# A change to a kernel

A Trainium2 kernel in raw Bass. Each change is traced through the code before it is run; then its result is given, and at the end why.

## The inputs

From the reference program:

~~~python
D_MODEL = 1024
BATCH = 1
SEQ = 1024
DEPTH = 1
DEC_BATCH = 8
DEC_SEQ = 8
PAST_LEN = 8192
PAGE_SIZE = 128
W_LRU = D_MODEL
LRU_BLOCKS = 8
LRU_BW = W_LRU // LRU_BLOCKS
CONV_W = 4
RG_C = 8.0
GLA_HEADS = 4
GLA_DK = (D_MODEL // 2) // GLA_HEADS
GLA_DV = D_MODEL // GLA_HEADS
GATE_RANK = 16
GATE_NORM = 16.0
CHUNK = 64
IN_SIZES = [W_LRU, W_LRU, GLA_HEADS * GLA_DK, GLA_HEADS * GLA_DK,
            GLA_HEADS * GLA_DV, GLA_HEADS * GLA_DV, GATE_RANK, 2 * D_MODEL]
N_IN = sum(IN_SIZES)
IN_SPLITS = [int(s) for s in np.cumsum(IN_SIZES)[:-1]]
EPS = 1e-6
kernel_name = "hawk_gla_parallel_gated_step"
_drawn_inputs = setup_inputs
def setup_inputs(seed: int = 0) -> dict:
    key = jax.random.key(seed)
    ks = jax.random.split(key, 24)
    nrm = lambda k_, shape, s: jax.random.normal(k_, shape, jnp.float32) * s
    u = jax.random.uniform(ks[9], (DEPTH, W_LRU), jnp.float32, 0.9, 0.999)
    s = u ** (1.0 / RG_C)
    lam = jnp.log(s) - jnp.log1p(-s)
    return {
        "x_prompt": nrm(ks[0], (BATCH, SEQ, D_MODEL), 1.0),
        "x_sample": nrm(ks[1], (DEC_BATCH, DEC_SEQ, D_MODEL), 1.0),
        "state_lru_h": nrm(ks[2], (DEPTH, DEC_BATCH, W_LRU), 0.5),
        "state_lru_conv": nrm(ks[3], (DEPTH, DEC_BATCH, CONV_W - 1, W_LRU), 1.0),
        "state_gla": nrm(ks[4], (DEPTH, DEC_BATCH, GLA_HEADS, GLA_DK, GLA_DV), 0.5),
        "norm_g": 1.0 + nrm(ks[5], (DEPTH, D_MODEL), 0.01),
        "w_in": nrm(ks[6], (DEPTH, D_MODEL, N_IN), D_MODEL ** -0.5),
        "conv_w": nrm(ks[7], (DEPTH, CONV_W, W_LRU), CONV_W ** -0.5),
        "conv_b": nrm(ks[8], (DEPTH, W_LRU), 0.01),
        "w_r": nrm(ks[10], (DEPTH, LRU_BLOCKS, LRU_BW, LRU_BW), LRU_BW ** -0.5),
        "b_r": nrm(ks[11], (DEPTH, W_LRU), 0.01),
        "w_i": nrm(ks[12], (DEPTH, LRU_BLOCKS, LRU_BW, LRU_BW), LRU_BW ** -0.5),
        "b_i": nrm(ks[13], (DEPTH, W_LRU), 0.01),
        "lam": lam,
        "w_a2": nrm(ks[14], (DEPTH, GATE_RANK, GLA_HEADS * GLA_DK), GATE_RANK ** -0.5),
        "b_a": nrm(ks[15], (DEPTH, GLA_HEADS * GLA_DK), 0.01),
        "gla_norm_g": 1.0 + nrm(ks[16], (DEPTH, GLA_HEADS * GLA_DV), 0.01),
        "w_lru_o": nrm(ks[17], (DEPTH, W_LRU, D_MODEL), W_LRU ** -0.5),
        "w_gla_o": nrm(ks[18], (DEPTH, GLA_HEADS * GLA_DV, D_MODEL), (GLA_HEADS * GLA_DV) ** -0.5),
        "b_merge": nrm(ks[19], (DEPTH, 2 * D_MODEL), 0.01),
        "w_out": nrm(ks[20], (DEPTH, D_MODEL, D_MODEL), D_MODEL ** -0.5),
        "final_norm_g": 1.0 + nrm(ks[21], (D_MODEL,), 0.01),
    }
def setup_inputs(seed=0):
    import zlib
    import numpy as np
    out = dict(_drawn_inputs(seed))
    spreads = {}
    factors = {'norm_g': 3.746,
     'b_r': 38.698,
     'b_i': 26.418,
     'b_a': 24.294,
     'gla_norm_g': 46.607,
     'b_merge': 28.717,
     'final_norm_g': 30.141,
     'conv_b': 3.263}
    for name, (base, spread) in spreads.items():
        noise = np.random.default_rng([zlib.crc32(name.encode()), seed]).standard_normal(out[name].shape)
        drawn = base * np.exp(spread * noise) if base else spread * noise
        out[name] = __import__('jax').numpy.asarray(drawn.astype(out[name].dtype))
    for name, factor in factors.items():
        out[name] = (out[name] * factor).astype(out[name].dtype)
    return out
~~~

## The kernel

This version passes the check below. Parts that the changes do not touch are left out, as marked.

~~~python
import concourse.bass as bass
from concourse import mybir
from contextlib import ExitStack
F32 = mybir.dt.float32
F32R = mybir.dt.float32r
BF16 = mybir.dt.bfloat16
U32 = mybir.dt.uint32
U16 = mybir.dt.uint16
ALU = mybir.AluOpType
ACT = mybir.ActivationFunctionType
P = 128
D = 1024
KT = D // P
SEQ = 1024
NSEQ, SLEN = 8, 8
STOK = NSEQ * SLEN
NTOK = SEQ + STOK
PIECE = 364
PIECES = 3
TOK = PIECE * PIECES
CONV = 4
HIST = CONV - 1
# ... lines 23 to 28 left out
NCHUNK = SEQ // CHUNK
TTILES = NCHUNK + 1
# ... lines 31 to 36 left out
COL_X, COL_Z, COL_Q, COL_K, COL_V, COL_ZG = 0, D, 2 * D, 2 * D + 512, 3 * D, 4 * D
COL_A = 5 * D
COL_GA = COL_A + RANK
COL_GB = COL_GA + D
N_IN = COL_GB + D
R_CONVW, R_CONVB, R_BR, R_BI, R_LAM, R_GN, R_BM, R_BA = 0, 4, 5, 6, 7, 8, 9, 11
R_H0, R_CS = 12, 20
NROW = R_CS + NSEQ * HIST
# ... lines 45 to 66 left out
def build(nc, t, out):
    ctx = ExitStack()
    with ctx:
        base = -(-nc.sbuf_base // 32) * 32
        def at(name, shape, dt, offset):
            return nc.alloc_sbuf_tensor_at(name, shape, dt, offset=base + offset)
        TILE = TOK * 4
# ... lines 74 to 80 left out
        xn = at("xn", [P, 2, KT, TOK], F32R, o_xn)
        raw = at("raw", [P, 2, KT, P], F32, o_raw)
        whi = at("whi", [P, 2, KT, P], F32R, o_hi)
        wlo = at("wlo", [P, 2, KT, P], F32R, o_lo)
        keep = at("keep", [P, KT, TOK], F32, o_keep)
        a = [o_const]
        def take(name, shape, dt, size):
            h = at(name, shape, dt, a[0])
            a[0] += -(-size // 32) * 32
            return h
        ident = take("ident", [P, P], F32, P * 4)
        vec = take("vec", [P, KT, NROW], F32, KT * NROW * 4)
# ... lines 93 to 95 left out
        rstd = take("rstd", [P, 32], F32, 128)
        o_glaconst = a[0]
        ones = take("ones", [P, P], F32, P * 4)
        notfirst = take("notfirst", [P, TOK], BF16, TOK * 2)
# ... lines 100 to 105 left out
        alo = take("alo", [3 * A2, TOK], F32R, TILE)
        tails = at("tails", [P, KT, NTAIL], F32, o_alo)
        o_last = o_alo + -(-(PIECES - 1) * PIECE * 4 // 32) * 32
        aw = at("aw", [P, KT, A2], F32R, o_last)
        araw = at("araw", [P, KT, RANK], F32, o_alo + KT * NTAIL * 4)
        assert KT * NTAIL * 4 + KT * RANK * 4 <= o_last - o_alo and o_last + KT * A2 * 4 <= o_alo + TILE
        o_work = a[0]
        w = [o_work]
        def work(name, shape, dt, size):
            h = at(name, shape, dt, w[0])
# ... lines 116 to 118 left out
        xc = work("xc", [P, TOK], F32, TILE)
        late = at("late", [P, 2, TOK], F32, w[0])
        xcs = work("xcs", [P, 2, TOK], F32R, 2 * TILE)
        tr = work("tr", [P, TOK], F32, TILE)
        ti = work("ti", [P, TOK], F32, TILE)
        dec = work("dec", [P, TOK], F32, TILE)
        wt = work("wt", [P, TOK], F32, TILE)
        tz = work("tz", [P, TOK], F32, TILE)
        sz = work("sz", [P, TOK], F32, TILE)
        hh = work("hh", [P, TOK], F32, TILE)
        fix = work("fix", [P, NSEQ], F32, NSEQ * 4)
        graw = work("graw", [P, 2, P], F32, 2 * P * 4)
        ghi = work("ghi", [P, 2, P], F32R, 2 * P * 4)
        glo = work("glo", [P, 2, P], F32R, 2 * P * 4)
        xt = at("xt", [P, TTILES, D], F32, o_work)
# ... lines 134 to 139 stand in the diff
        qb = work("qb", [P, TOK], F32, TILE)
        kb = work("kb", [P, TOK], F32, TILE)
        gb = work("gb", [P, TOK], F32, TILE)
        skey = at("skey", [P, P], F32R, w[0])
        svhi = at("svhi", [P, DV], F32R, w[0] + P * 4)
        svlo = at("svlo", [P, DV], F32R, w[0] + (P + DV) * 4)
        dd = work("dd", [P, TOK], F32, TILE)
        qk = work("qk", [P, 2, TOK], F32, 2 * TILE)
        qks = work("qks", [P, len(SLEVELS), STOK], F32, len(SLEVELS) * STOK * 4)
        vT = work("vT", [P, TOK], F32, TILE)
        vv = work("vv", [P, TTILES, DV], F32, TTILES * DV * 4)
        att = work("att", [P, TTILES, P], F32, TTILES * P * 4)
        skeys = at("skeys", [P, NSEQ, P], F32R, w[0])
        kt = work("kt", [P, TOK], F32, TILE)
        kT = work("kT", [P, TTILES, P], F32, TTILES * P * 4)
# ... lines 155 to 157 left out
        assert w[0] <= nc.sbuf_usable_end - base and o_work + 2 * KT * TILE <= nc.sbuf_usable_end - base
        assert NTAIL * KT * 4 <= TILE
        oo = [gb, kb]
        inv = qk[:, 1, :]
        ring = [dd, kt]
        wos = at("wos", [P, 2, KT, D], F32R, o_xn)
        woraw = at("woraw", [P, D], F32, o_xn + 2 * KT * D * 4)
        mal = at("mal", [P, 2, NTOK], F32, o_glaconst)
        assert o_glaconst + 2 * NTOK * 4 <= o_work
        w[0] = o_work
        ms = (whi, wlo)
        xr = work("xr", [P, 2, D], F32, 2 * D * 4)
        yy = work("yy", [P, 2, D], F32, 2 * D * 4)
        fng = work("fng", [P, D], F32, D * 4)
        junk1 = work("junk1", [P, D], F32, D * 4)
        ylo = work("ylo", [STOK, D], F32, D * 4)
# ... lines 174 to 179 stand in the diff
            return ps[:, b + j, 0:columns(j).stop - columns(j).start]
        def slot3(b):
            return ps[:, b:b + PIECES, 0:PIECE]
        def p3(ap):
            return ap.rearrange("p (a b) -> p a b", a=PIECES)
        scratch = nc.dram_tensor("branch_a", (KT, P, TOK), F32, kind="Internal").ap()
# ... lines 186 to 192 stand in the diff
            "r_done", "i_done", "r_tanh", "i_tanh", "a_ok", "t_ok", "i_x", "a_sq", "w_ok", "m_ok", "u_ok",
            "fix_step", "h_ok", "hz_ok", "h_tail", "tails_T", "tails_ok", "tails_out",
            "act_hi", "act_lo", "ga_done", "ma_ok", "ma_out",
            "dve_passed", "pe_passed", "sp_passed", "act_passed",
            "alo_in", "alo_hi", "alo_lo", "alo_mm", "alo_first", "alo_ok", "wa2_in", "wa2_hi", "wa2_lo", "att_zero", "c_full", "c_act", "c_dve",
            "g_abs", "g_exp", "g_ln", "g_ok", "b_ok", "q_ok", "k_ok", "lev_d", "lev_e", "lev_qk", "vT_ok",
            "kt_d", "kt_e", "kt_ok", "qb_e", "qb_ok", "dlast_ok", "st_ok", "ktm_ok", "att_step", "st0_in", "st_out", "st0_out",
            "smp_hi", "smp_lo", "smask_ok", "o_sq", "sq_sum", "n_rstd", "zg_tanh", "zg_silu", "o_norm", "og0_ok", "og1_ok",
            "gb_tanh0", "gb_tanh1", "wo_in", "wo_hi", "wo_lo", "mal_in0", "mal_in1", "yb_part", "merged0", "merged1",
            "fng_in", "m_hi", "m_lo", "y_mm", "y_res", "y_sq", "y_rms", "y_rstd", "y_ok", "y_out0", "y_out1",
            "ylo_ok", "ylo_add", "yh_mm", "yh_res", "yh_sq", "yh_sum", "yh_rms",
        )}
        s_x = [sem(f"x_in{n}") for n in range(4)]
        s_raw = [sem(f"raw_in{n}") for n in range(2)]
        s_xr = [sem(f"xr_in{n}") for n in range(2)]
# ... lines 208 to 229 left out
        w_in = t["w_in"][0].rearrange("(k p) n -> p k n", p=P)
# ... lines 231 to 239 left out
        SAMPLE, LAST = 1, TTILES - 1
        def store_y(sp, n):
            dst, r0, nr = y_rows[ORDER[n]]
            if n == LAST:
                for e in range(2):
                    sp.wait_ge(s["y_ok"], n + 1 + e)
                    sp.dma_start(dst[r0:r0 + nr, e * 512:(e + 1) * 512], yy[0:nr, n % 2, e * 512:(e + 1) * 512]).then_inc(y_out[n % 2], 16)
                return
            sp.wait_ge(s["y_ok"], n + 1)
            sp.dma_start(dst[r0:r0 + nr, :], yy[0:nr, n % 2, :]).then_inc(y_out[n % 2], 16)
        block = ctx.enter_context(nc.Block())
        @block.sync
        def _(sp):
            def load_x(n):
                src, r0, nr = x_rows[n]
# ... lines 255 to 263 stand in the diff
            row(R_CONVW, t["conv_w"][0])
            for r, name in ((R_CONVB, "conv_b"), (R_BR, "b_r"), (R_BI, "b_i"), (R_LAM, "lam"), (R_GN, "gla_norm_g"), (R_BA, "b_a")):
                row(r, t[name])
            row(R_BM, t["b_merge"].rearrange("o (r d) -> (o r) d", r=2))
            row(R_H0, t["state_lru_h"][0])
# ... lines 269 to 275 stand in the diff
            def load(n, slot, src):
                sp.wait_ge(s["lo_ok"], n - 1)
                sp.sem_inc(s["sp_passed"], 1)
                sp.dma_start(raw[:, slot], src).then_inc(s_raw[slot], 16)
            def load_gates(i):
                sp.dma_start(graw[:, 0], t["w_r"][0][i]).then_inc(s["g_in"], 16)
                sp.dma_start(graw[:, 1], t["w_i"][0][i]).then_inc(s["g_in"], 16)
            sp.wait_ge(s["x_T"], TTILES)
            load_gates(0)
            sp.dma_start(araw[:, :, :], w_in[:, :, COL_A:COL_A + RANK]).then_inc(s["alo_in"], 16)
            with sp.Fori(1, KT) as i:
                load(2 * i, 0, w_in[:, :, bass.ds(i * P + COL_X, P)])
                load(2 * i + 1, 1, w_in[:, :, bass.ds(i * P + COL_Z, P)])
                sp.wait_ge(s["g_lo"], i)
                load_gates(i)
            for i in range(2):
                load(N_MIXA + i, i, w_in[:, :, COL_GA + i * P:COL_GA + (i + 1) * P])
            with sp.Fori(0, KT - 2) as i:
                load(2 * i + N_MIXA + 2, 0, w_in[:, :, bass.ds(i * P + (COL_GA + 2 * P), P)])
# ... lines 295 to 297 left out
            with sp.Fori(0, HEADS) as h:
                for j, (col, step) in enumerate(((COL_Q, P), (COL_K, P), (COL_V, DV), (COL_V + P, DV), (COL_ZG, DV), (COL_ZG + P, DV))):
                    load(6 * h + (N_GLA + j), (N_GLA + j) % 2, w_in[:, :, bass.ds(h * step + col, P)])
# ... lines 301 to 305 left out
            with sp.Fori(0, KT // 2) as i:
                for j in range(2):
                    load(2 * i + (N_GB + j), (N_GB + j) % 2, w_in[:, :, bass.ds(i * 2 * P + (COL_GB + j * P), P)])
            sp.wait_ge(s["ma_out"], 16 * KT)
            with sp.Fori(0, KT // 2) as i:
                for j in range(2):
# ... lines 312 to 316 left out
                    sp.dma_start(mal[:, j, :], scratch[2 * i + j][:, 0:NTOK]).then_inc(mal_in[j], 16)
            sp.wait_ge(s["job_done"], N_YB + KT)
            sp.dma_start(fng[:, :], t["final_norm_g"].rearrange("(o d) -> o d", o=1).to_broadcast([P, D])).then_inc(s["fng_in"], 16)
            for n in range(TTILES):
# ... lines 321 to 326 left out
            store_y(sp, TTILES - 1)
# ... lines 328 to 331 left out
        def _(pool):
            n = [0]
            def step(ins):
                n[0] += 1
                ins.then_inc(s["pool_step"], 1)
                pool.wait_ge(s["pool_step"], n[0])
            for name in STARTS_AT_ONE:
                pool.sem_inc(s[name], 1)
            step(pool.memset(ident[:, :], 0.0))
            pool.affine_select(out=ident[:, :], in_=ident[:, :], compare_op=ALU.not_equal, fill=1.0, base=0,
                               pattern=[[-1, P]], channel_multiplier=1).then_inc(s["ident_ok"], 1)
            def lo(i, c):
                pool.wait_ge(s["hi_ok"], 2 * i + (c + 1))
                pool.tensor_tensor(wlo[:, c % 2], raw[:, c % 2], whi[:, c % 2].bitcast(F32), ALU.subtract).then_inc(s["lo_ok"], 1)
# ... lines 346 to 368 left out
            step(pool.memset(notfirst[:, SEQ:NTOK].rearrange("p (n c) -> p n c", c=SLEN)[:, :, 0:1], 0.0))
            pool.memset(notfirst[:, NTOK:TOK], 0.0).then_inc(s["masks_ok"], 1)
            lo(1, 1)
            with pool.Fori(2, (N_YB + KT) // 2) as i:
                lo(i, 0)
                lo(i, 1)
        @block.tensor
        def _(pe):
            def split_product(dst, wh, wl, mh, ml, first, last):
                pe.matmul(dst, wh, mh, start=first, stop=False)
                pe.matmul(dst, wh, ml, start=False, stop=False)
                return pe.matmul(dst, wl, mh, start=False, stop=last)
            def piece(c, b, mov, j, ks=range(KT)):
                for k in ks:
                    cols = columns(j)
# ... lines 384 to 389 stand in the diff
                    ins = piece(c, b, mov, j)
                ins.then_inc(s["job_done"], 1)
            def x_transpose(n):
                nr = x_rows[n][2]
                pair = ps[:, bankX[n % 2], :]
                pe.wait_ge(s["x_scaled"], n + 1)
                if n >= 2:
                    pe.wait_ge(s["x_lo"], n - 1)
                for k in range(KT):
                    ins = pe.transpose(pair[:, k // 4, (k % 4) * P:(k % 4) * P + nr], xt[0:nr, n, k * P:(k + 1) * P],
                                       ident[0:nr, 0:nr])
                ins.then_inc(s["x_T"], 1)
# ... lines 402 to 432 stand in the diff
            pe.wait_ge(s["pad_ok"], 2)
            pe.wait_ge(s["vec_ok"], 1)
            piece(0, bankA, xn, 2).then_inc(s["job_done"], 1)
            piece(1, bankB, xn, 2).then_inc(s["job_done"], 1)
            def gate_pair(i, evacuated, gates):
                pe.wait_ge(s["xc_lo"], i + 1)
                pe.wait_ge(s["g_lo"], i + 1)
                for g in gates:
                    b = (bankA, bankB)[g]
                    if g == 0:
                        pe.wait_ge(s["x_evac"], evacuated)
                        pe.wait_ge(s["r_tanh"], i + ONE)
                    else:
                        pe.wait_ge(s["z_silu"], i + (ONE + 1))
                    for j in range(PIECES):
                        cols = columns(j)
                        ins = split_product(part_of(b, j), ghi[:, g, :], glo[:, g, :], xcs[:, 0, cols], xcs[:, 1, cols],
                                            True, True)
                    ins.then_inc(s["r_done"] if g == 0 else s["i_done"], 1)
            with pe.Fori(0, KT - 1) as i:
                pe.wait_ge(s["x_evac"], i + 1)
                pe.wait_ge(s["r_tanh"], i + ONE)
                job(i, N_LRU + 2, bankA, xn)
                gate_pair(i, i + 2, (1, 0))
                pe.wait_ge(s["i_tanh"], i + (ONE + 1))
                job(i, N_LRU + 3, bankB, xn)
            gate_pair(KT - 1, KT, (0, 1))
            pe.wait_ge(s["r_tanh"], KT + ONE)
            job(0, N_MIXA, bankA, xn)
            pe.wait_ge(s["i_tanh"], KT + ONE)
            job(0, N_MIXA + 1, bankB, xn)
            pe.wait_ge(s["ga_done"], 1)
            job(0, N_MIXA + 2, bankA, xn)
            pe.wait_ge(s["ga_done"], 2)
            with pe.Fori(0, KT - 3) as i:
                pe.wait_ge(s["ma_ok"], i + ONE)
                pe.wait_ge(s["lo_ok"], 2 * i + (N_MIXA + 4))
                for k in range(KT):
                    pe.wait_ge(s["act_lo"], k + 1)
                    piece(N_MIXA + 3, bankB, act_s, 0, range(k, k + 1))
                piece(N_MIXA + 3, bankB, act_s, 1)
                piece(N_MIXA + 3, bankB, act_s, 2).then_inc(s["job_done"], 1)
                pe.wait_ge(s["ga_done"], i + 3)
                job(i, N_MIXA + 4, bankA, xn)
# ... lines 477 to 483 left out
            for k in range(KT):
                ins = pe.transpose(ps[0:NTAIL, 6 + k // 4, (k % 4) * P:(k % 4 + 1) * P], tails[:, k, :], ident[:, :])
# ... lines 486 to 488 left out
            for j in range(PIECES):
                for k in range(KT):
                    for r in range(2):
                        ins = pe.matmul(ps[0:2 * RANK, bankA + j, 0:PIECE], aw[:, k, :], xn[:, r, k, j * PIECE:(j + 1) * PIECE],
                                        start=(k == 0 and r == 0), stop=(k == KT - 1 and r == 1))
                ins.then_inc(s["alo_mm"], 1)
            pe.wait_ge(s["masks_ok"], 1)
            pe.wait_ge(s["alo_ok"], 2)
            pe.wait_ge(s["lo_ok"], N_GLA + 1)
            piece(N_GLA, bankA, xn, 0)
            piece(N_GLA, bankA, xn, 1)
            pe.wait_ge(s["alo_ok"], PIECES)
            piece(N_GLA, bankA, xn, 2).then_inc(s["job_done"], 1)
            pe.wait_ge(s["tails_ok"], 2)
            pe.wait_ge(s["ma_ok"], KT + ONE)
            with pe.Fori(0, HEADS) as h:
# ... lines 505 to 507 left out
                def gate(j):
                    def emit(b):
                        return pe.matmul(ps[:, b, 0:PIECE], wa2[:, :], alo[:, j * PIECE:(j + 1) * PIECE], start=True, stop=True)
                    c_step(f"g{j}", emit)
                def diagonal(n):
                    def emit(b):
                        for c in range(4):
                            cols = slice((4 * n + c) * P, (4 * n + c + 1) * P)
                            ins = pe.matmul(ps[:, b, c * P:(c + 1) * P], kb[:, cols], qb[:, cols], start=True, stop=True)
# ... lines 517 to 526 left out
                def turn(n):
                    def emit(b):
                        for i in range(2):
                            ins = pe.transpose(ps[:, b, i * P:(i + 1) * P], att[:, 4 * n + 2 * i + 1, :], ident[:, :])
                        return ins
                    c_step(f"att{n}", emit)
                def sample_levels(b):
                    for l, m in enumerate(SLEVELS):
                        pe.matmul(ps[0:STOK, b, 32 * l:32 * l + 32], qks[:, l, :], half(qks[:, l, :], m, 1), start=True, stop=True)
                    return pe.matmul(ps[0:STOK, b, 128:128 + STOK], kb[:, SEQ:NTOK], qb[:, SEQ:NTOK], start=True, stop=True)
                def transposes(prefix, src, groups):
                    for name in groups:
                        g = "abc".index(name)
                        def emit(b):
                            if g == 2:
                                pe.sem_inc(s["pe_passed"], 1)
                            for n in range(4 * g, min(4 * g + 4, TTILES)):
                                nr = P if n < NCHUNK else STOK
                                ins = pe.transpose(ps[0:nr, b, (n % 4) * P:(n % 4 + 1) * P], src[:, n * P:n * P + nr], ident[:, :])
# ... lines 546 to 563 left out
                def part(c, b, j, ks=range(KT)):
                    ins = piece(N_GLA + c, b, xn, j, ks)
# ... lines 566 to 589 left out
                def mean_square(j):
                    def emit(b):
                        return pe.matmul(ps[:, b, 0:PIECE], ones[:, :], qk[:, 0, j * PIECE:(j + 1) * PIECE], start=True, stop=True)
                    c_step(f"nrm{j}", emit)
                def start_job(c):
                    pe.wait_ge(s["lo_ok"], 6 * h + (N_GLA + c + 1))
# ... lines 596 to 682 left out
            job(0, N_GB + 1, bankB, xn)
            with pe.Fori(1, KT // 2) as i:
                for j, b in ((0, bankA), (1, bankB)):
                    pe.wait_ge(gb_tanh[j], i + ONE)
                    job(i, N_GB + j, b, xn)
# ... lines 688 to 695 left out
            def out_part(slot, e, ks):
                b = (bankA, bankB)[slot]
                for k in ks:
                    ins = split_product(ps[:, b + e, :], ms[0][:, slot, k, :], ms[1][:, slot, k, :],
# ... lines 700 to 719 left out
            out_part(0, 1, (KT - 1,)).then_inc(s["y_mm"], 1)
            pe.wait_ge(merged[1], KT // 2 + ONE)
            sample_tile()
            with pe.Fori(1, NCHUNK // 2) as i:
                for slot in range(2):
                    pe.wait_ge(s["y_res"], 2 * i + (slot - 1))
                    out_tile(2 * i + slot, slot)
            pe.wait_ge(s["y_res"], NCHUNK - 1)
            pe.wait_ge(s["m_lo"], LAST + 2)
            for e in range(2):
                out_part(0, e, range(KT)).then_inc(s["yh_mm"], 1)
        @block.scalar
        def _(act):
            def hi(i, c):
                act.wait_ge(s_raw[c % 2], 16 * i + 16 * (c // 2 + 1))
# ... lines 735 to 741 stand in the diff
                nr = x_rows[n][2]
                act.wait_ge(s_x[n % 4], 16 * (n // 4 + 1))
                act.activation(junk0[0:nr, :], xt[0:nr, n, :], ACT.Square, accum_out=ssum[0:nr, n:n + 1]).then_inc(s["x_sq"], 1)
                act.wait_ge(s["x_sq"], n + 1)
                act.wait_ge(s["eps_ok"], 1)
                act.activation(rstd[0:nr, n:n + 1], ssum[0:nr, n:n + 1], ACT.Sqrt, scale=1.0 / D, bias=ssum[0:nr, 31:32]).then_inc(s["x_rms"], 1)
            def x_hi(n):
                nr = x_rows[n][2]
                act.wait_ge(s["x_T"], n + 1)
                act.activation(xn[:, 0, :, n * P:n * P + nr].rearrange("p (a c) n -> p a c n", a=2),
                               ps[:, bankX[n % 2], :].rearrange("p a (c n) -> p a c n", n=P)[:, :, :, 0:nr],
# ... lines 753 to 765 stand in the diff
            act.wait_ge(s["tiny_ok"], 1)
            act.activation(tiny[:, 0, :], tiny[:, 0, :], ACT.Exp, scale=-1.0).then_inc(s["tiny_ok"], 1)
            act.wait_ge(s["x_T"], TTILES)
            act.wait_ge(s["x_lo"], TTILES)
            def evacuate_x(i):
                act.wait_ge(s["x_tail"], i + ONE)
                act.activation(xbuf[:, HIST:HIST + 2 * PIECE].rearrange("p (a b) -> p a b", a=2), ps[:, bankA:bankA + 2, 0:PIECE], ACT.Copy)
                act.activation(xbuf[:, HIST + 2 * PIECE:XS], ps[:, bankA + 2, 0:SEQ - 2 * PIECE], ACT.Copy)
                act.activation(xbuf[:, XS:XW].rearrange("p (q n) -> p q n", q=NSEQ)[:, :, HIST:HIST + SLEN],
                               ps[:, bankA + 2, SEQ - 2 * PIECE:NTOK - 2 * PIECE].rearrange("p (q n) -> p q n", q=NSEQ),
                               ACT.Copy).then_inc(s["x_evac"], 1)
            def gate_hi(i):
                act.wait_ge(s["g_in"], 32 * (i + 1))
                act.activation(ghi[:, :, :], graw[:, :, :], ACT.Copy).then_inc(s["g_hi"], 1)
            def conv_hi(i):
                act.wait_ge(s["conv_step"], 8 * (i + 1))
                act.activation(xcs[:, 0, :], xc[:, :], ACT.Copy).then_inc(s["xc_hi"], 1)
# ... lines 783 to 786 left out
            def i_gate_tanh(i, dst):
                act.wait_ge(s["dvec_ok"], 1)
# ... lines 789 to 804 left out
            hi(0, 2)
# ... lines 806 to 808 left out
            hi(0, 3)
            conv_hi(0)
            def act_step(i):
# ... lines 812 to 815 left out
                hi(i, 4)
# ... lines 817 to 819 left out
            with act.Fori(0, KT - 2) as i:
# ... lines 821 to 823 left out
                hi(i, 5)
# ... lines 825 to 828 left out
            hi(KT - 2, 5)
# ... lines 830 to 833 left out
            act.activation(aw[:, :, 0:RANK], araw[:, :, :], ACT.Copy).then_inc(s["alo_hi"], 1)
            hi(0, N_MIXA + 2)
# ... lines 836 to 844 left out
            for k in range(3):
                act.activation(act_s[:, 0, k, :], keep[:, k, :], ACT.Copy).then_inc(s["act_hi"], 1)
            act.wait_ge(s["act_lo"], 1)
            gate_a(0, bankA, N_MIXA + 1)
            with act.Fori(3, KT) as i:
                act.activation(act_s[:, 0, i, :], keep[:, i, :], ACT.Copy).then_inc(s["act_hi"], 1)
            act.wait_ge(s["act_lo"], 3)
            gate_a(1, bankB, N_MIXA + 2)
            hi(0, N_MIXA + 3)
            gate_a(2, bankA, N_MIXA + 3)
            hi(0, N_MIXA + 4)
            act.wait_ge(s["act_lo"], KT)
            with act.Fori(0, KT - 3) as i:
                hi(i, N_MIXA + 5)
                store_a(i)
                gate_a(i + 3, bankA, 2 * i + (N_MIXA + 5))
                hi(i, N_MIXA + 6)
            hi(0, N_MIXA + 2 * KT - 1)
            store_a(KT - 3)
            hi(0, N_MIXA + 2 * KT)
            store_a(KT - 2)
            hi(0, N_MIXA + 2 * KT + 1)
            store_a(KT - 1)
            act.wait_ge(s["tails_T"], 1)
            for j in range(PIECES):
                act.wait_ge(s["alo_mm"], j + 1)
                for r in (0, 2):
                    ins = act.activation(alo[r * A2:(r + 1) * A2, j * PIECE:(j + 1) * PIECE], ps[0:A2, bankA + j, 0:PIECE], ACT.Copy)
                ins.then_inc(s["alo_first"], 1)
            act.wait_ge(s["ma_out"], 16 * KT)
            for n in range(2):
                act.activation(trow[:, n * 512:(n + 1) * 512], ps[0:NTAIL, 6 + n, :], ACT.Copy).then_inc(s["tails_ok"], 1)
# ... lines 877 to 880 left out
            def wa2_high(h):
                act.wait_ge(s["wa2_in"], 96 * h + 96)
                act.activation(wa2[:, :], wa2_raw[:, :], ACT.Copy).then_inc(s["wa2_hi"], 1)
            def act_head(h, last):
# ... lines 885 to 888 left out
                def token_tiles(prefix, dst, groups):
                    for name in groups:
                        g = "abc".index(name)
                        full(prefix + name)
                        if g < 2:
                            act.activation(dst(4 * g, 4, P), ps[:, bank(prefix + name), :].rearrange("p (c n) -> p c n", n=P),
                                           ACT.Copy).then_inc(s["c_act"], 1)
                        else:
                            act.activation(dst(8, 1, STOK), ps[0:STOK, bank(prefix + name), 0:P].rearrange("p (c n) -> p c n", n=P),
                                           ACT.Copy).then_inc(s["c_act"], 1)
                def level_exp(l):
                    m = LEVELS[l]
                    n = SEQ if m > SLEVELS[0] else NTOK
# ... lines 902 to 907 left out
                act.activation(p3(qb[:, :]), slot3(bankA), ACT.Copy, scale=float(DK) ** -0.5).then_inc(s["q_ok"], 1)
                hi(3 * h, N_GLA + 2)
                act.wait_ge(s["og0_ok"], h + ONE)
                for j in range(PIECES):
                    full(f"g{j}")
                    act.sem_inc(s["act_passed"], 1)
                    act.activation(gb[:, j * PIECE:(j + 1) * PIECE], ps[:, bank(f"g{j}"), 0:PIECE], ACT.Identity,
# ... lines 915 to 923 left out
                act.activation(p3(kb[:, :]), slot3(bankB), ACT.Copy).then_inc(s["k_ok"], 1)
                level_exp(0)
                level_exp(1)
                hi(3 * h, N_GLA + 3)
# ... lines 928 to 931 left out
                act.activation(p3(vT[:, :]), slot3(bankA), ACT.Copy).then_inc(s["vT_ok"], 1)
                hi(3 * h, N_GLA + 4)
# ... lines 934 to 943 left out
                act.activation(p3(vT[:, :]), slot3(bankB), ACT.Copy).then_inc(s["vT_ok"], 1)
                hi(3 * h, N_GLA + 5)
                token_tiles("vt1", value1, "a")
                act.activation(dlast[:, 0:NCHUNK], gb[:, CHUNK - 1:SEQ:CHUNK], ACT.Exp, scale=1.0 / GATE_NORM)
                act.activation(dlast[:, NCHUNK:NCHUNK + NSEQ], gb[:, SEQ + SLEN - 1:NTOK:SLEN], ACT.Exp, scale=1.0 / GATE_NORM).then_inc(s["dlast_ok"], 1)
                act.wait_ge(s["kt_d"], h + 1)
                act.activation(kt[:, 0:NTOK], kt[:, 0:NTOK], ACT.Exp, scale=1.0 / GATE_NORM).then_inc(s["kt_e"], 1)
# ... lines 951 to 955 left out
                hi(3 * h, N_GLA + 6)
                token_tiles("kT", key, "abc")
                for n in range(2):
                    full(f"att{n}")
                    act.activation(att[:, 4 * n + 1:4 * n + 4:2, :], ps[:, bank(f"att{n}"), 0:2 * P].rearrange("p (c n) -> p c n", n=P),
                                   ACT.Copy).then_inc(s["c_act"], 1)
                act.wait_ge(s["qb_ok"], h + 1)
                act.wait_ge(*emptied(h, "kTc"))
                act.activation(skey[0:STOK, :], kT[0:STOK, NCHUNK, :], ACT.Copy)
                for r in range(2):
                    ins = act.activation(svhi[r * STOK:(r + 1) * STOK, :], vv[0:STOK, NCHUNK, :], ACT.Copy)
# ... lines 967 to 970 left out
                for g in range(2):
                    for d in range(VH):
                        full(f"O{g}{d}")
                        act.activation(oo[d][:, g * 512:(g + 1) * 512], ps[:, bank(f"O{g}{d}"), :], ACT.Copy).then_inc(s["c_act"], 1)
                def squares(cols):
                    for d in range(VH):
                        act.activation(qk[:, d, cols], oo[d][:, cols], ACT.Square).then_inc(s["o_sq"], 1)
                act.wait_ge(*emptied(h, "O11"))
                squares(slice(0, SEQ))
                hi(3 * h, N_GLA + 7)
                full("Os")
                act.activation(oo[0][:, SEQ:NTOK], ps[:, bank("Os"), 0:STOK], ACT.Copy)
                act.activation(oo[1][:, SEQ:NTOK], ps[:, bank("Os"), STOK:2 * STOK], ACT.Copy).then_inc(s["c_act"], 1)
                act.wait_ge(*emptied(h, "Os"))
                squares(slice(SEQ, TOK))
# ... lines 986 to 988 left out
                for j in range(PIECES):
                    full(f"nrm{j}")
                    act.activation(inv[:, j * PIECE:(j + 1) * PIECE], ps[:, bank(f"nrm{j}"), 0:PIECE], ACT.Ln,
# ... lines 992 to 1004 left out
            def gated_hi(i):
                act.activation(act_s[:, 0, i, :], keep[:, i, :], ACT.Copy).then_inc(s["act_hi"], 1)
            def gate_b(i, j):
# ... lines 1008 to 1011 left out
                hi(i, N_GB + j + 2)
# ... lines 1013 to 1021 left out
            def w_out_hi(i, j):
                act.wait_ge(s["wo_in"], 32 * i + 16 * (j + 1))
                act.activation(wos[:, 0, 2 * i + j, :], woraw[:, :], ACT.Copy).then_inc(s["wo_hi"], 1)
            with act.Fori(0, KT // 2 - 1) as i:
                for j in range(2):
                    w_out_hi(i, j)
                    act.wait_ge(s["job_done"], 2 * i + (N_YB + j + 1))
                    hi(i, N_YB + j + 2)
            for j in range(2):
                w_out_hi(KT // 2 - 1, j)
            def merged_hi(n):
# ... lines 1033 to 1035 left out
                ins = act.activation(ms[0][:, n % 2, :, 0:nr], keep[:, :, r0:r0 + nr], ACT.Copy)
                if n == SAMPLE:
                    ins = act.activation(ms[1][:, n % 2, :, 0:nr], keep[:, :, r0:r0 + nr], ACT.Copy)
# ... lines 1039 to 1042 left out
            act.activation(ms[0][:, 0, 0:KT - 1, :], keep[:, 0:KT - 1, 0:P], ACT.Copy).then_inc(s["m_hi"], 1)
            act.wait_ge(s["job_done"], N_YB + KT)
            act.wait_ge(merged[1], KT // 2 + ONE)
            act.activation(ms[0][:, 0, KT - 1, :], keep[:, KT - 1, 0:P], ACT.Copy).then_inc(s["m_hi"], 1)
            for n in range(LAST):
                nr = x_rows[ORDER[n]][2]
                merged_hi(n + 1)
                if n == SAMPLE:
                    act.wait_ge(s["y_mm"], n + 1)
                    act.activation(ylo[:, :].rearrange("p (a b) -> p a b", a=2), ps[STOK:P, bankB:bankB + 2, :], ACT.Copy,
                                   scale=0.25).then_inc(s["ylo_ok"], 1)
                act.wait_ge(s["y_res"], n + 1)
                act.activation(junk1[0:nr, :], yy[0:nr, n % 2, :], ACT.Square, accum_out=ssum[0:nr, 16 + n:17 + n]).then_inc(s["y_sq"], 1)
                act.wait_ge(s["y_sq"], n + 1)
                act.activation(rstd[0:nr, 16 + n:17 + n], ssum[0:nr, 16 + n:17 + n], ACT.Sqrt, scale=1.0 / D,
                               bias=ssum[0:nr, 31:32]).then_inc(s["y_rms"], 1)
            for e in range(2):
                act.wait_ge(s["yh_res"], e + 1)
                act.activation(junk1[:, e * 512:(e + 1) * 512], yy[:, LAST % 2, e * 512:(e + 1) * 512], ACT.Square,
                               accum_out=ssum[:, 16 + LAST + e:17 + LAST + e]).then_inc(s["yh_sq"], 1)
            act.wait_ge(s["yh_sq"], 2)
            act.wait_ge(s["yh_sum"], 1)
            act.activation(rstd[:, 16 + LAST:17 + LAST], ssum[:, 17 + LAST:18 + LAST], ACT.Sqrt, scale=1.0 / D,
                           bias=ssum[:, 16 + LAST:17 + LAST]).then_inc(s["yh_rms"], 1)
# ... lines 1067 to 1076 stand in the diff
                dve.wait_ge(s["x_hi"], n + 1)
                for a in range(2):
                    ks = slice(a * KT // 2, (a + 1) * KT // 2)
                    ins = dve.tensor_tensor(xn[:, 1, ks, cols], ps[:, bankX[n % 2], :].rearrange("p a (c n) -> p a c n", n=P)[:, a, :, 0:nr],
                                            xn[:, 0, ks, cols].bitcast(F32), ALU.subtract)
                ins.then_inc(s["x_lo"], 1)
            def x_scale(n):
                nr = x_rows[n][2]
                dve.wait_ge(s["x_rms"], n + 1)
# ... lines 1086 to 1092 stand in the diff
                x_lo(n)
                if n + 2 < TTILES:
                    x_scale(n + 2)
                if n == 4:
                    dve.wait_ge(s["rows_T"], 1)
                    dve.tensor_copy(vec[:, :, :], ps[:, bankR, 0:KT * NROW].rearrange("p (k r) -> p k r", k=KT)).then_inc(s["vec_ok"], 1)
            n_tiny = [2]
            def tiny_step(ins):
                n_tiny[0] += 1
                ins.then_inc(s["tiny_ok"], 1)
                dve.wait_ge(s["tiny_ok"], n_tiny[0])
            dve.wait_ge(s["tiny_ok"], 2)
            e, r, q, mx, v = (tiny[:, n, :] for n in range(5))
            tiny_step(dve.tensor_scalar(r, e, 2.0, None, ALU.add))
            tiny_step(dve.reciprocal(r, r))
            tiny_step(dve.tensor_tensor(e, e, r, ALU.mult))
# ... lines 1109 to 1118 left out
            dve.tensor_scalar(dvec[:, :, V_BMA:V_BMB + 1], vec[:, :, R_BM:R_BM + 2], 0.5, None, ALU.mult).then_inc(s["dvec_ok"], 1)
            dve.wait_ge(s["x_T"], TTILES)
            dve.memset(xbuf[:, 0:HIST], 0.0)
            dve.memset(xc[:, NTOK:TOK], 0.0)
            hist = xbuf[:, XS:XW].rearrange("p (q n) -> p q n", q=NSEQ)
            def conv(i):
                dve.tensor_copy(hist[:, :, 0:HIST], vec[:, i, R_CS:NROW].rearrange("p (q n) -> p q n", q=NSEQ)).then_inc(s["hist_ok"], 1)
# ... lines 1126 to 1129 left out
                xcq = xc[:, SEQ:NTOK].rearrange("p (q n) -> p q n", q=NSEQ)
# ... lines 1131 to 1161 left out
            def recurrence(i, gate, ti, dec):
                first_a = dec[:, SEQ:NTOK:SLEN]
                first_u = ti[:, SEQ:NTOK:SLEN]
# ... lines 1165 to 1178 left out
                dve.tensor_copy(tails[:, i, T_H + 1:T_H + 1 + NSEQ], hh[:, SEQ + SLEN - 1:NTOK:SLEN]).then_inc(s["h_tail"], 1)
# ... lines 1180 to 1215 left out
            for j in range(PIECES):
                cols = slice(j * PIECE, (j + 1) * PIECE)
                dve.wait_ge(s["alo_first"], j + 1)
                dve.tensor_tensor(alo[A2:2 * A2, cols], ps[0:A2, bankA + j, 0:PIECE], alo[0:A2, cols].bitcast(F32),
# ... lines 1220 to 1222 left out
            dve.wait_ge(s["masks_ok"], 1)
# ... lines 1224 to 1231 left out
            def dve_head(h, last):
                def full(name):
                    dve.wait_ge(s["c_full"], full_at(h, name))
                def distance(l):
                    m = LEVELS[l]
                    n = SEQ if m > SLEVELS[0] else NTOK
# ... lines 1238 to 1240 left out
                    dve.tensor_tensor(ring[l % 2][:, 0:n].rearrange("p (n m) -> p n m", m=2 * m), v,
                                      v[:, :, m - 1:m].to_broadcast([P, n // (2 * m), 2 * m]), ALU.subtract).then_inc(s["lev_d"], 1)
                def level_operands(l):
# ... lines 1244 to 1248 left out
                    if m in SLEVELS:
                        dst = qks[:, SLEVELS.index(m), :]
                        dve.tensor_tensor(half(dst, m, 0), half(kb[:, SEQ:NTOK], m, 0), half(src[:, SEQ:NTOK], m, 0), ALU.mult)
                        dve.tensor_tensor(half(dst, m, 1), half(qb[:, SEQ:NTOK], m, 1), half(src[:, SEQ:NTOK], m, 1), ALU.mult)
# ... lines 1253 to 1262 left out
                def keep_level(l):
# ... lines 1264 to 1266 left out
                    for w in range(2):
                        dst = att[:, w:NCHUNK:2, :].rearrange("p i (q h m) -> p i q h m", h=2, m=m)[:, :, :, 1 - w, :]
                        mask = lmask[:, l, w, :].bitcast(U16).rearrange("p (o q m) -> p o q m", o=1, m=m).to_broadcast([P, PAIRS, 64 // m, m])
# ... lines 1270 to 1272 left out
                def keep_diagonal(n):
                    full(f"dg{n}")
                    order(f"dg{n}")
                    mask = ident[:, :].bitcast(U32).rearrange("p (o m) -> p o m", o=1).to_broadcast([P, 4, P])
# ... lines 1277 to 1294 left out
                for l in range(1, len(LEVELS)):
# ... lines 1296 to 1298 left out
                    if l == len(LEVELS) - 2:
                        dve.wait_ge(s["lev_qk"], h * len(LEVELS) + (l + 1))
                        for c0, c1, n in ((0, SEQ, CHUNK), (SEQ, NTOK, SLEN)):
                            v = gb[:, c0:c1].rearrange("p (c n) -> p c n", n=n)
                            ins = dve.tensor_tensor(kt[:, c0:c1].rearrange("p (c n) -> p c n", n=n),
                                                    v[:, :, n - 1:n].to_broadcast([P, (c1 - c0) // n, n]), v, ALU.subtract)
# ... lines 1305 to 1308 left out
                dve.tensor_tensor(kt[:, 0:NTOK], kt[:, 0:NTOK], kb[:, 0:NTOK], ALU.mult).then_inc(s["kt_ok"], 1)
# ... lines 1310 to 1317 left out
                dve.copy_predicated(att[0:STOK, NCHUNK, 0:STOK], ident[0:STOK, 0:STOK].bitcast(U32),
# ... lines 1319 to 1343 left out
                dve.tensor_tensor(skeys[:, :, :], skey[:, :].bitcast(F32).rearrange("p (o n) -> p o n", o=1).to_broadcast([P, NSEQ, P]),
                                  smask[:, :].rearrange("p (q o) -> p q o", o=1).to_broadcast([P, NSEQ, P]), ALU.mult).then_inc(s["ktm_ok"], 1)
                def add_squares(m):
                    cols = (slice(0, SEQ), slice(SEQ, TOK))[m]
                    dve.wait_ge(s["o_sq"], 4 * h + (2 * m + 2))
                    dve.tensor_tensor(qk[:, 0, cols], qk[:, 0, cols], qk[:, 1, cols], ALU.add).then_inc(s["sq_sum"], 1)
# ... lines 1350 to 1383 left out
            def merge(i, j):
# ... lines 1385 to 1392 left out
                dve.tensor_tensor(tile[:, 0:NTOK], tile[:, 0:NTOK], mal[:, j, :], ALU.add).then_inc(merged[j], 1)
            def first_lo(m):
                ks = (slice(0, KT - 1), slice(KT - 1, KT))[m]
# ... lines 1396 to 1414 left out
            for n in range(LAST):
# ... lines 1416 to 1434 left out
                r = rstd[0:nr, 16 + n:17 + n]
# ... lines 1436 to 1438 left out
            halves = [slice(e * 512, (e + 1) * 512) for e in range(2)]
# ... lines 1440 to 1442 left out
            for e in range(2):
                dve.wait_ge(s["yh_mm"], e + 1)
                dve.scalar_tensor_tensor(y[:, halves[e]], ps[:, bankA + e, :], 0.25, xr[:, LAST % 2, halves[e]], ALU.mult, ALU.add).then_inc(s["yh_res"], 1)
                if e == 0:
                    dve.wait_ge(s["yh_sq"], 1)
                    dve.tensor_scalar(ssum[:, 16 + LAST:17 + LAST], ssum[:, 16 + LAST:17 + LAST], 1.0 / D, EPS, ALU.mult, ALU.add).then_inc(s["yh_sum"], 1)
            dve.wait_ge(s["yh_rms"], 1)
            r = rstd[:, 16 + LAST:17 + LAST]
            dve.reciprocal(r, r).then_inc(s["y_rstd"], 1)
            dve.wait_ge(s["y_rstd"], TTILES)
            for e in range(2):
                dve.scalar_tensor_tensor(y[:, halves[e]], y[:, halves[e]], r, fng[:, halves[e]], ALU.mult, ALU.mult).then_inc(s["y_ok"], 1)
INPUTS = ["x_prompt", "x_sample", "state_lru_h", "state_lru_conv", "state_gla", "norm_g", "w_in", "conv_w", "conv_b",
          "w_r", "b_r", "w_i", "b_i", "lam", "w_a2", "b_a", "gla_norm_g", "w_lru_o", "w_gla_o", "b_merge", "w_out",
          "final_norm_g"]
OUTPUTS = [(1, SEQ, D), (NSEQ, SLEN, D), (1, 1, D), (1, 1, HIST, D), (1, 1, HEADS, DK, DV),
           (1, NSEQ, D), (1, NSEQ, HIST, D), (1, NSEQ, HEADS, DK, DV)]
# ... lines 1460 to 1473 left out
~~~

## The check

Each version is built for the chip and then run in the instruction-level simulator with its race detector on. The run must end, and the outputs must be finite and agree with the reference within bounds. A version can fail by a data race, a semaphore race, a deadlock, NaN or inf, wrong values, a read of memory that it has not written, or a refusal by the build. The simulator fills memory that was never written with NaN and refuses most reads of bytes that still belong to an earlier tile.

## Change 1, to the kernel above

~~~diff
--- before.py
+++ after.py
@@ -134,6 +134,8 @@
         ngb = at("ngb", [P, D], F32, o_work + TTILES * D * 4)
         junk0 = at("junk0", [P, D], F32, o_work + (TTILES + 1) * D * 4)
         rows = at("rows", [NROW, D], F32, o_work + (TTILES + 2) * D * 4)
+        ngr = at("ngr", [1, D], F32, o_work + (TTILES + 3) * D * 4)
+        one = at("one", [1, P], F32, o_work + (TTILES + 4) * D * 4)
         act_s = at("act_s", [P, 2, KT, TOK], F32R, o_work)
         trow = at("trow", [NTAIL, D], F32, o_keep)
         w[0] = o_work
@@ -174,6 +176,7 @@
         ps = ctx.enter_context(nc.psum_tensor("ps", [P, 8, 512], F32))
         bankA, bankB = 0, 3
         bankX, bankR = (slice(6, 8), slice(4, 6)), 2
+        NG_BANKS = slice(1, 4, 2)
         def columns(j):
             return slice(j * PIECE, min((j + 1) * PIECE, NTOK))
         def part_of(b, j):
@@ -186,7 +189,7 @@
         def sem(name):
             return ctx.enter_context(nc.semaphore(name))
         s = {n: sem(n) for n in (
-            "rows_in", "ng_in", "ident_ok", "rows_T", "vec_ok", "dvec_ok", "tiny_ok", "masks_ok", "pool_step",
+            "rows_in", "ng_in", "one_ok", "ng_mm", "ng_ok", "ident_ok", "rows_T", "vec_ok", "dvec_ok", "tiny_ok", "masks_ok", "pool_step",
             "x_sq", "x_rms", "x_rstd", "x_scaled", "x_T", "x_hi", "x_lo", "pad_ok", "eps_ok",
             "hi_ok", "lo_ok", "job_done",
             "g_in", "g_hi", "g_lo", "x_evac", "hist_ok", "conv_step", "x_tail", "xc_hi", "xc_lo", "z_tanh", "z_silu",
@@ -255,9 +258,10 @@
                 sp.dma_start(xt[0:nr, n, :], src[r0:r0 + nr, :]).then_inc(s_x[n % 4], 16)
             load_x(0)
             load_x(1)
+            sp.dma_start(raw[:, 0], w_in[:, :, COL_X:COL_X + P]).then_inc(s_raw[0], 16)
             load_x(2)
-            sp.dma_start(raw[:, 0], w_in[:, :, COL_X:COL_X + P]).then_inc(s_raw[0], 16)
             load_x(3)
+            sp.dma_start(raw[:, 1], w_in[:, :, COL_Z:COL_Z + P]).then_inc(s_raw[1], 16)
             def row(r, ap):
                 sp.dma_start(rows[r:r + ap.shape[0], 0:ap.shape[1]], ap).then_inc(s["rows_in"], 16)
             sp.wait_ge(s["pad_ok"], 1)
@@ -269,7 +273,6 @@
             row(R_CS, t["state_lru_conv"][0].rearrange("b k w -> (b k) w"))
             sp.wait_ge(s["x_sq"], 1)
             load_x(4)
-            sp.dma_start(raw[:, 1], w_in[:, :, COL_Z:COL_Z + P]).then_inc(s_raw[1], 16)
             for n in range(5, TTILES):
                 sp.wait_ge(s["x_sq"], n - 3)
                 load_x(n)
@@ -384,6 +387,11 @@
                     ins = split_product(part_of(b, j), whi[:, c % 2, k, :], wlo[:, c % 2, k, :],
                                         mov[:, 0, k, cols], mov[:, 1, k, cols], k == 0, k == KT - 1)
                 return ins
+            def token_columns(n):
+                cols = slice(n * P, min((n + 1) * P, PIECE))
+                for k in range(KT):
+                    split_product(ps[:, bankA, cols], whi[:, 0, k, :], wlo[:, 0, k, :], xn[:, 0, k, cols], xn[:, 1, k, cols],
+                                  k == 0, k == KT - 1)
             def job(i, c, b, mov):
                 pe.wait_ge(s["lo_ok"], 2 * i + (c + 1))
                 for j in range(PIECES):
@@ -402,31 +410,42 @@
             def keep_busy(count):
                 for _ in range(count):
                     pe.transpose(ps[:, bankA, 0:P], ident[:, :], ident[:, :])
+            pe.wait_ge(s["one_ok"], 1)
+            pe.wait_ge(s["ng_in"], 16)
+            for e in range(2):
+                ins = pe.matmul(ps[:, NG_BANKS, :][:, e, :], one[:, :], ngr[:, e * 512:(e + 1) * 512], start=True, stop=True)
+            ins.then_inc(s["ng_mm"], 1)
             pe.wait_ge(s["ident_ok"], 1)
-            keep_busy(36)
-            for n in range(4):
-                x_transpose(n)
-                keep_busy(8 if n < 3 else 2)
-            pe.wait_ge(s["rows_in"], 16 * 10)
-            for k in range(KT):
-                ins = pe.transpose(ps[:, bankR, k * NROW:(k + 1) * NROW], rows[:, k * P:(k + 1) * P], ident[0:NROW, 0:NROW])
-            ins.then_inc(s["rows_T"], 1)
+            keep_busy(14)
+            x_transpose(0)
+            keep_busy(6)
+            x_transpose(1)
+            keep_busy(8)
+            pe.wait_ge(s["lo_ok"], 1)
+            for n in range(3):
+                pe.wait_ge(s["x_lo"], n + 1)
+                token_columns(n)
+                if n < 2:
+                    x_transpose(n + 2)
+                if n == 1:
+                    pe.wait_ge(s["rows_in"], 16 * 10)
+                    for k in range(KT):
+                        ins = pe.transpose(ps[:, bankR, k * NROW:(k + 1) * NROW], rows[:, k * P:(k + 1) * P], ident[0:NROW, 0:NROW])
+                    ins.then_inc(s["rows_T"], 1)
             FIRST, SECOND = range(KT // 2), range(KT // 2, KT)
-            pe.wait_ge(s["x_lo"], 3)
-            pe.wait_ge(s["lo_ok"], 1)
-            piece(0, bankA, xn, 0, FIRST)
             x_transpose(4)
-            piece(0, bankA, xn, 0, SECOND)
-            x_transpose(5)
+            pe.wait_ge(s["ng_ok"], 1)
+            pe.wait_ge(s["x_scaled"], 2)
             pe.wait_ge(s["lo_ok"], 2)
             piece(1, bankB, xn, 0, FIRST)
+            x_transpose(5)
+            piece(1, bankB, xn, 0, SECOND)
             x_transpose(6)
-            piece(1, bankB, xn, 0, SECOND)
-            x_transpose(7)
             pe.wait_ge(s["x_lo"], 6)
             piece(0, bankA, xn, 1, FIRST)
+            x_transpose(7)
+            piece(0, bankA, xn, 1, SECOND)
             x_transpose(8)
-            piece(0, bankA, xn, 1, SECOND)
             pe.wait_ge(s["x_lo"], TTILES - 1)
             piece(1, bankB, xn, 1)
             pe.wait_ge(s["x_lo"], TTILES)
@@ -735,7 +754,7 @@
                 if not isinstance(i, int) or c >= 2:
                     act.wait_ge(s["job_done"], 2 * i + (c - 1))
                 act.activation(whi[:, c % 2], raw[:, c % 2], ACT.Copy).then_inc(s["hi_ok"], 1)
-            act.dma_start(ngb[:, :], t["norm_g"][0:1, :].to_broadcast([P, D])).then_inc(s["ng_in"], 16)
+            act.dma_start(ngr[:, :], t["norm_g"][0:1, :]).then_inc(s["ng_in"], 16)
             act.wait_ge(s["eps_ok"], 1)
             act.activation(rstd[:, 31:32], ssum[:, 31:32], ACT.Sqrt)
             def x_rms(n):
@@ -753,13 +772,14 @@
                                ACT.Copy).then_inc(s["x_hi"], 1)
             x_rms(0)
             x_rms(1)
+            act.wait_ge(s["ng_mm"], 1)
+            act.activation(ngb[:, :].rearrange("p (a b) -> p a b", a=2), ps[:, NG_BANKS, :], ACT.Copy).then_inc(s["ng_ok"], 1)
+            hi(0, 0)
             for n in range(TTILES):
                 x_hi(n)
                 if n + 2 < TTILES:
                     x_rms(n + 2)
                 if n == 1:
-                    hi(0, 0)
-                if n == 3:
                     hi(0, 1)
             act.wait_ge(s["vec_ok"], 1)
             act.activation(tiny[:, 0, :], vec[:, :, R_LAM], ACT.Abs).then_inc(s["tiny_ok"], 1)
@@ -1067,10 +1087,11 @@
         @block.vector
         def _(dve):
             dve.memset(ssum[:, 31:32], EPS).then_inc(s["eps_ok"], 1)
+            dve.memset(ps[:, bankA + 2:bankB + 3:3, NTOK - 2 * PIECE:PIECE], 0.0)
+            dve.memset(one[:, :], 1.0).then_inc(s["one_ok"], 1)
             dve.memset(rows[:, :], 0.0).then_inc(s["pad_ok"], 1)
-            dve.memset(xn[:, :, :, NTOK:TOK].bitcast(F32), 0.0)
-            dve.memset(ps[:, bankA + 2:bankB + 3:3, NTOK - 2 * PIECE:PIECE], 0.0).then_inc(s["pad_ok"], 1)
-            dve.wait_ge(s["ng_in"], 16)
+            dve.memset(xn[:, :, :, NTOK:TOK].bitcast(F32), 0.0).then_inc(s["pad_ok"], 1)
+            dve.wait_ge(s["ng_mm"], 1)
             def x_lo(n):
                 nr = x_rows[n][2]
                 cols = slice(n * P, n * P + nr)
@@ -1086,7 +1107,12 @@
                 dve.reciprocal(rstd[0:nr, n:n + 1], rstd[0:nr, n:n + 1]).then_inc(s["x_rstd"], 1)
                 dve.wait_ge(s["x_rstd"], n + 1)
                 tile = xt[0:nr, n, :]
-                dve.scalar_tensor_tensor(tile, tile, rstd[0:nr, n:n + 1], ngb[0:nr, :], ALU.mult, ALU.mult).then_inc(s["x_scaled"], 1)
+                if n == 2:
+                    dve.wait_ge(s["ng_ok"], 1)
+                gains = ngb[0:nr, :]
+                if n < 2:
+                    tile, gains = tile.rearrange("p (a b) -> p a b", a=2), ps[0:nr, NG_BANKS, :]
+                dve.scalar_tensor_tensor(tile, tile, rstd[0:nr, n:n + 1], gains, ALU.mult, ALU.mult).then_inc(s["x_scaled"], 1)
             x_scale(0)
             x_scale(1)
             for n in range(TTILES):
~~~

### Trace

1. Hunks in order.
- `ngr` [1, D] and `one` [1, P] are placed at o_work + (TTILES+3)·4096 and (TTILES+4)·4096.
- `NG_BANKS = slice(1, 4, 2)` names PSUM banks 1 and 3.
- Semaphores `one_ok`, `ng_mm`, `ng_ok` are added.
- SP: the raw[:, 0] load moves before x2, and raw[:, 1] moves after x3.
- PE: adds `token_columns` (bank 0), two broadcast matmuls, fewer filler transposes and a new startup order.
- ACT: `norm_g` goes to one row of `ngr`; banks 1 and 3 are copied to `ngb`; hi(0,0) and hi(0,1) come earlier.
- DVE: memsets are reordered, the `ng_in` wait becomes `ng_mm`, and x_scale(0) and x_scale(1) read gains from PSUM.

2. Space and aliasing. Tiles of 128 tokens over 1088 give TTILES = 9. `one` ends at 13·4096 + 512 = 53760 bytes past o_work. The assert on `o_work + 2 * KT * TILE` covers 69888, so both fit. The early overlay is `xt`..`rows`; `ngr` starts at 49152, after `rows` ends. Could a work buffer (graw, ghi or glo lie near this offset; lines 116 to 118 are left out) overwrite `ngr` while it is needed? `load_gates(0)` follows `sp.wait_ge(s["x_T"], TTILES)`, and the PE broadcast precedes every x_transpose in its program. The Trainium skill says matmuls complete in program order, so this closes. DVE writes xbuf and xc after the same wait.

3. New operands. `one` is written by `dve.memset(one[:, :], 1.0)...one_ok`, and `ngr` by the ACT-queue DMA with `ng_in` += 16. PE waits for `one_ok` 1 and `ng_in` 16. Each matmul has K = 1, M = 128, N = 512 in fp32, one full bank each: e=0 to bank 1, e=1 to bank 3. Both start at partition 0. The product 1·g is the gain broadcast over 128 partitions. `ng_mm` sits on the second matmul, so both have landed.

4. DVE gains. For n < 2, `tile.rearrange("p (a b) -> p a b", a=2)` is [128, 2, 512], and `ps[0:nr, NG_BANKS, :]` has the same shape. One input is in PSUM and one in SBUF, plus a pointer scalar, so the one-PSUM-tensor limit holds. Half a = 0 is bank 1, gains 0..511. Values match. For n = 2, DVE waits `ng_ok` 1 before reading `ngb`; later tiles follow in DVE order. ACT's copy has [128, 2, 512] on both sides.

5. Memsets. The PSUM memset touches banks 2 and 5, columns 360..363. Does it lose its signal now that `pad_ok` moved? The later `one_ok`, `pad_ok` 1 and `pad_ok` 2 increments are on the same FIFO engine. PE writes bank 2 after `rows_in` 160, which follows SP's `pad_ok` wait; it writes bank 5 first in x_transpose(1), after `x_scaled` 2. R_CS + 24 = 44 rows, and 8·44 = 352 < 360, so rows_T leaves the bank 2 pad. `pad_ok` still totals 2, and the xn padding memset carries the second.

6. Startup run. ACT: x_rms(0), x_rms(1), wait `ng_mm`, copy, hi(0,0) waiting `s_raw[0]` 16, x_hi(0). SP sends raw0 after x1 without a wait. PE: broadcast, x_transpose(0) on `x_scaled` 1, x_transpose(1) on 2, then `lo_ok` 1. Pool's early lo calls are in left-out lines; lo(0,0) itself needs only `hi_ok` 1, which ACT gives before any x_hi.
Trip n=0: `x_lo` 1, columns 0:128, x_transpose(2) needs `x_scaled` 3 and `x_lo` 1; x_rms(2) is after x_hi(0), and x_scale(2) after x_lo(0).
Trip n=1: `x_lo` 2, columns 128:256, x_transpose(3), then ten rows loads (1 + 6 + 1 + 1 + 1) give 160.
Trip n=2: `x_lo` 3, columns 256:364, no transpose.

7. Remaining transposes. x_transpose(4) needs `x_lo` 3 and `x_scaled` 5. hi(0,1) after x_hi(1) waits `s_raw[1]` 16, sent before the rows, and gives `hi_ok` 2 and so `lo_ok` 2. x_transpose(5) needs `x_lo` 4, x_transpose(6) needs 5. Then `x_lo` 6 admits columns 364:728, whose last tile is 5 (640..767). x_transpose(7) needs 6, x_transpose(8) needs 7. DVE at n=4 wants `rows_T`, issued before x_transpose(4). x_T reaches 9. No cycle appears.

8. Bank 0 accumulation. Each `token_columns` completes k = 0..7 before the next group starts. The next start clears written bits across the bank but not data, by the Trainium skill's PSUM page, and columns are disjoint: 0:128, 128:256, 256:364. Finished columns keep their sums. Fillers into bank 0 all precede. Transposes use 6/7 and 4/5, and rows_T uses 2. The later `piece(0, bankA, xn, 1, ...)` and `(…, 2)` fill banks 1 and 2, so job 0 still increments `job_done` once.

9. Reuse of banks 1 and 3. Could PE overwrite gains still being read? Bank 3 is first rewritten by `piece(1, bankB, xn, 0, FIRST)`, after `ng_ok` 1 and `x_scaled` 2, which cover the ACT copy and both DVE reads. Bank 1 is rewritten later still. Bank 4 in `piece(1, bankB, xn, 1)` follows `x_lo` 8, so x_transpose(7)'s reads are done.

10. ACT against DVE on banks 1 and 3. ACT's copy waits only for `ng_mm` after issuing x_rms(1); x_scale(1) waits for `x_rms` 2. Nothing orders the two reads, and they are likely to overlap. The Trainium skill states that on silicon two engines reading one bank × quadrant collide. No bytes are changed by either, so it is not a data race in the write/read sense. Whether the detector counts read against read is not settled by the printed lines; this remains the open risk.

11. Semaphores. `ng_in`, `one_ok`, `ng_mm` and `ng_ok` each have one producer and one final value. `s_raw` counts keep one 16 each before the loops. `s_x` loads are unchanged. No intermediate value is ambiguous.

12. Weighing. Dependencies, counts, shapes and banks close. The riskiest new access is the pair of unordered reads of banks 1 and 3; writes to those banks are closed by `pe.wait_ge(s["ng_ok"], 1)` with `pe.wait_ge(s["x_scaled"], 2)`. A pass is forecast, with a bank-conflict report (B) as the alternative.

Verdict before the run: it passes the check (chance of passing: 72 in 100).

### Result

The version failed with a data race.

~~~text
PsumBankConflict: PSUM bank conflict (core 0): DVE READ(ps) and the earlier Activation READ(ps) both use PSUM bank 1, partitions 0-31, and nothing orders them: the earlier instruction is Activation instruction #7 and engine DVE is only synchronized with Activation instructions through #4.
Prior Instruction I-3350 : ACT Activation wait:S[ng_mm]>=1 out=[dt.float32@ngb_86_set:[[1024, 128], [1, 1024]]] in=[dt.float32@ps_set+512:[[4096, 128], [1024, 2], [1, 512]], 0, 1, 0] func=ActivationFunctionType.Copy  update:S[ng_ok]++1
Current Instruction I-4337 : DVE TensorScalarPtr wait:S[x_rstd]>=1 out=[dt.float32@xt_85_set:[[9216, 128], [1, 1024]]] in=[dt.float32@xt_85_set:[[9216, 128], [1, 1024]], dt.float32@rstd_59_set:[[32, 128], [1, 1]], dt.float32@ps_set+512:[[4096, 128], [1024, 2], [1, 512]]] op0=AluOpType.mult reverse0=False op1=AluOpType.mult reverse1=False apply_transpose=False is_tensor_scalar_addr=False is_scalar_tensor_tensor=True is_tensor_tensor_scan=False negate_second_output=False  update:S[x_scaled]++1
~~~

## Trying a fix

Step 10 found this: I-3350 is ACT's copy into `ngb`, instruction #7, and I-4337 is `x_scale(0)`, synchronized with ACT only through #4. A repair must order both early DVE reads of banks 1 and 3 before that copy; a wait for `x_scaled` 2 does so.

~~~diff
--- before.py
+++ after.py
@@ -774,4 +774,5 @@
             x_rms(1)
             act.wait_ge(s["ng_mm"], 1)
+            act.wait_ge(s["x_scaled"], 2)
             act.activation(ngb[:, :].rearrange("p (a b) -> p a b", a=2), ps[:, NG_BANKS, :], ACT.Copy).then_inc(s["ng_ok"], 1)
             hi(0, 0)
~~~

`x_scaled` 2 comes after both DVE reads of banks 1 and 3, and `x_scale(2)` reads `ngb` instead. No cycle arises: the two scales need `ng_mm` and `x_rms` 2, and ACT has issued `x_rms(1)` before the new wait. The third increment follows `ng_ok`, so the count is unambiguous. PE still waits for `ng_ok` before reusing the banks. A second fault in the new startup order, hidden so far, is the main risk. Chance of passing: 88 in 100.

The patched version passed the check.

The run confirms that `x_scaled` 2 before the copy orders it after both early DVE reads, with no deadlock and no second fault behind it; the patched version was not run on a chip. The patch cures the fault and keeps all of change 1. It gives up any overlap of the copy with those reads, and also holds back `hi(0, 0)` and `x_hi(0)`, which do not need the wait; `hi(0, 0)` could stand before it. The sentence that a repair "must order both early DVE reads of banks 1 and 3 before that copy" is too strict: by the rule, the copy may also come first, with `x_scale(0)` waiting for `ng_ok` 1 before its read and `x_scale(1)` following in DVE order. That version was not run.

## Why change 1 failed

The deciding rule, in the message and on the Trainium skill's PSUM page alike, is that two engines on one bank and quadrant need an order, reads included. Before the change the gains reached `ngb` by a DMA and DVE read them from SBUF after `ng_in` 16, so banks 1 and 3 had no two early readers.

Results on a chip would be at risk if the reads overlap: the page measured ScalarE-read with VectorE-read raising `PSUM_COLLISION`, with colliding reads mostly returning wrong data.

The trace in hindsight. Step 10 found the two engines and the two banks and wrote "Nothing orders the two reads", then left the outcome open with "Whether the detector counts read against read is not settled", and step 12 said that banks close and forecast a pass. The PSUM page says "reads against reads included", and the result reports this conflict as a data race, so the missing order was enough.

Step 10 argued from x_scale(1) and did not state that x_scale(0) is just as unordered: it waits for `x_rms` 1, and ACT's copy waits for nothing that DVE does in x_scale(0). Step 9 checked only PE's rewriting of the banks, not the two readers against each other.

The failing run stopped at this conflict. The patched version ran to the end and passed, and it showed no fault in what steps 3 to 8 had accepted.

To carry over. When a change lets two of the engines PE, ACT and DVE access one PSUM bank and quadrant, look for semaphore waits that order each such pair of accesses, in either direction, even when both only read. An unordered pair is a fault here, not an open risk.
